# A change to a kernel

A Trainium2 kernel in raw Bass. Each change is traced through the code before it is run; then its result is given, and at the end why.

## The inputs

From the reference program:

~~~python
D_MODEL = 1024
BATCH = 1
SEQ = 512
DEPTH = 1
PLE_DIM = 256
D_FF = 2816
MLA_HEADS = 8
MLA_NOPE = 64
MLA_ROPE = 32
MLA_QK = MLA_NOPE + MLA_ROPE
MLA_V = 64
MLA_Q_RANK = 256
MLA_KV_RANK = 128
ROPE_THETA = 10000.0
DIFF_HEADS = 4
DIFF_QK = 64
DIFF_V = 2 * DIFF_QK
MIX_WIDTH = MLA_HEADS * MLA_V + DIFF_HEADS * DIFF_V
IN_SIZES = (MLA_Q_RANK, MLA_KV_RANK, MLA_ROPE,
            DIFF_HEADS * 2 * DIFF_QK, DIFF_HEADS * 2 * DIFF_QK, DIFF_HEADS * DIFF_V)
N_IN = sum(IN_SIZES)
IN_OFFSETS = [int(v) for v in np.cumsum(IN_SIZES)[:-1]]
Q_BLOCK = 128
EPS = 1e-6
CHUNK = 64
N_META = 16
HEAD_DIM = 64
ROPE_DIM = HEAD_DIM // 4
ROPE_THETA_2 = 500000.0
SB_HEADS = 8
DSA_HEADS = 8
KV_LATENT = 128
NOPE_DIM = HEAD_DIM - ROPE_DIM
IDX_HEADS = 8
IDX_DIM = 64
TOPK_MAX = 256
N_GROUPS = 4
EXP_PER_GROUP = 8
N_EXPERTS = N_GROUPS * EXP_PER_GROUP
TOP_E = 2
D_EXPERT = 512
EXPERT_BLOCK = 128
NORM_EPS = 1e-6
SB_W = SB_HEADS * HEAD_DIM
DSA_W = DSA_HEADS * HEAD_DIM
def setup_inputs(seed=0):
    out = dict(first_inputs(seed))
    for name, value in second_inputs(seed + 1).items():
        if name != "x":
            out[name + "_2"] = value
    return out
def setup_inputs(seed=0):
    import zlib
    import numpy as np
    out = dict(_drawn_inputs(seed))
    spreads = {}
    factors = {'g_ffn1': 2.9,
     'g_q_lat': 8.0,
     'g_kv_lat': 4.904,
     'g_mla_q': 8.0,
     'g_mla_k': 7.337,
     'g_diff_q': 3.609,
     'g_diff_k': 3.032,
     'g_diff_sub': 3.057,
     'g_ffn2': 3.96,
     'g_ple_in': 6.951,
     'b_ple_gate': 6.067,
     'g_ple_out': 3.373,
     'norm_mix_g_2': 3.454,
     'b_group_2': 48.168,
     'b_router_2': 41.064,
     'norm_final_g_2': 8.1,
     'norm_ffn_g_2': 8.0}
    for name, (base, spread) in spreads.items():
        noise = np.random.default_rng([zlib.crc32(name.encode()), seed]).standard_normal(out[name].shape)
        drawn = base * np.exp(spread * noise) if base else spread * noise
        out[name] = __import__('jax').numpy.asarray(drawn.astype(out[name].dtype))
    for name, factor in factors.items():
        out[name] = (out[name] * factor).astype(out[name].dtype)
    return out
~~~

## The kernel

This version passes the check below. Parts that the changes do not touch are left out, as marked.

~~~python
from contextlib import ExitStack
import numpy as np
import concourse.bass as bass
from concourse import mybir
from concourse.bass import ds
F32 = mybir.dt.float32
I32 = mybir.dt.int32
U32 = mybir.dt.uint32
ALU = mybir.AluOpType
ACT = mybir.ActivationFunctionType
AX = mybir.AxisListType.X
# ... lines 12 to 18 stand in the diff
S2 = S1 + META
FF = 2816
FT = FF // P
TOK_TILES = [(0, 128), (128, 128), (256, 128), (384, 128), (512, 16)]
TAIL0 = S2 - 32
UNCUT = META + 64
CHOICE_TILES = [(UNCUT, 128), (UNCUT + 128, 128), (UNCUT + 256, 128), (UNCUT + 384, 64)]
KEYS = tuple(lo + w for lo, w in CHOICE_TILES)
EPS = 1e-6
BIG = 1e30
MLA_SCALE = 96 ** -0.5
HEAD_SCALE = 64 ** -0.5
# ... lines 31 to 35 left out
SPILL = (2 * S2 - EXPERTS) // ROWS
PAIRS = BASE + SPILL
class Geometry:
    def __init__(self, tokens, cuts):
        self.T, self.cuts, self.n = tokens, cuts, tokens // cuts
    def psum(self, PS, bank, lo=0, hi=P):
        if self.cuts == 1:
            return PS[lo:hi, bank, 0:self.n]
        return PS[lo:hi, bank:bank + 2, 0:self.n]
    def row(self, ap):
        if self.cuts == 1:
            return ap
        return ap.rearrange("p (c n) -> p c n", c=2)
    def matmul(self, nc, PS, bank, lhsT, rhs, start, stop, lo=0, m=P):
        for c in range(self.cuts):
            last = nc.tensor.matmul(PS[lo:lo + m, bank + c, 0:self.n], lhsT,
                                    rhs[:, c * self.n:(c + 1) * self.n], start=start, stop=stop)
        return last
G1 = Geometry(S1, 1)
G2 = Geometry(S2, 2)
class Seen:
    def __init__(self):
        self.n = 0
    def after(self, k=1):
        self.n += k
        return self.n
class Ring:
    def __init__(self):
        self.next, self.loads, self.uses = 0, [0, 0], [0, 0]
    def chunk(self, dmas=1):
        s = self.next
        self.next ^= 1
        self.loads[s] += 16 * dmas
        self.uses[s] += 1
        return s, self.loads[s], self.uses[s]
    def looped(self, i, k, dmas=1):
        s = self.next ^ k
        return s, i * (16 * dmas) + (self.loads[s] + 16 * dmas), i + (self.uses[s] + 1)
    def loop_over(self, count, dmas=1):
        for s in range(2):
            self.loads[s] += 16 * dmas * count
            self.uses[s] += count
SHAPE_CONSTS = (("ident", P), ("tri", P), ("before", P), ("strict", P), ("negdiag", P), ("bd64", P), ("bd32", P),
# ... lines 79 to 95 left out
    for n, _ in GAINS[-4:]:
# ... lines 97 to 127 left out
    cos2, sin2 = np.ones((64, S2), f), np.zeros((64, S2), f)
    cos2[0:8], cos2[8:16] = np.cos(ang), np.cos(ang)
    sin2[0:8], sin2[8:16] = np.sin(ang), np.sin(ang)
    c["c_cos2"], c["c_sin2"] = np.tile(cos2, (2, 1)), np.tile(sin2, (2, 1))
# ... lines 132 to 136 left out
    c["c_cidk"] = np.tile(cid[None, :S2], (P, 1))
# ... lines 138 to 151 left out
def program(nc, I, out, dbg=None, stop=99):
    ctx = ExitStack()
    with ctx:
# ... lines 155 to 157 left out
        PS = ctx.enter_context(nc.psum_tensor("PS", [P, 8, 512], F32))
# ... lines 159 to 169 left out
        hT = at(HT0, KD, S2)
        h1 = hT[:, :, META:S2]
        xnT = at(XN0, KD, S2)
        slots = [at(WS0 + 3072 * s, 3072) for s in range(2)]
        def slot(s, off, *shape):
            return at(WS0 + 3072 * s + off, *shape)
# ... lines 176 to 180 left out
        C = {n: const(w) for n, w in SHAPE_CONSTS}
# ... lines 182 to 184 left out
        ident = C["ident"]
# ... lines 186 to 190 left out
        w_ready = [sem(f"w_ready{s}") for s in range(2)]
        w_used = [sem(f"w_used{s}") for s in range(2)]
# ... lines 193 to 195 left out
        def stage(eng, name):
            n = stage_no[name] = stage_no.get(name, 0) + 1
            eng.drain().then_inc(stage_done, 1)
            eng.wait_ge(stage_done, WORKERS * n)
# ... lines 200 to 203 left out
        def bc(ap, n):
            return ap.unsqueeze(len(ap.shape)).to_broadcast(list(ap.shape) + [n])
# ... lines 206 to 218 left out
        def after(e, s, k=1):
            count(e, s)
            return seen[e][id(s)].after(k)
        RSTD0 = WORDS - 2 * S2
        rstd, lnv = at(RSTD0, S2), at(RSTD0 + S2, S2)
        LN_EXP, SILU, SIGMOID, EXP = "natural_log_exp_and_others", "silu_and_others", "sigmoid_and_others", "exp_and_others"
# ... lines 225 to 227 left out
        def norm_front_act(act, src, squares, ready, lo=0):
# ... lines 229 to 246 left out
        def norm_pe(pe, G, squares):
            pe.wait_ge(sq_ready, after("pe", sq_ready, KD))
            G.matmul(nc, PS, 6, ones, squares[:, KD - 1, :], False, True).then_inc(ss_ready, 1)
        def norm_act(act, G, src, squares=None, row_done=None):
            if squares is not None:
                row_done()
                nc.scalar.activation(squares[:, KD - 1, :], src[:, KD - 1, :], ACT.Square).then_inc(sq_ready, 1)
            act.wait_ge(ss_ready, after("act", ss_ready))
            nc.scalar.activation(G.row(lnv[:, 0:G.T]), G.psum(PS, 6), ACT.Ln, bias=eps_col, scale=1.0 / D)
            act.drain()
            nc.scalar.activation(rstd[:, 0:G.T], lnv[:, 0:G.T], ACT.Exp, scale=-0.5).then_inc(rstd_ready, 1)
        def norm_dve(dve, G, src, gain, dest=None, signal=True):
            dest = xnT if dest is None else dest
            dve.wait_ge(rstd_ready, after("dve", rstd_ready))
            for a in range(KD):
                last = nc.vector.scalar_tensor_tensor(dest[:, a, 0:G.T], src[:, a, :], gain[:, a:a + 1],
                                                      rstd[:, 0:G.T], ALU.mult, ALU.mult)
                if signal:
                    last.then_inc(xn_ready, 1)
        def ffn_row_done(act, rnd):
            return lambda: act.wait_ge(d_taken, 9 * ((rnd + 1) * DPAIRS - 1) + DOWN_TAKES["P4"])
        def rows_added(act):
            return lambda: act.wait_ge(acc_free, 2 + count("act", acc_free))
        SQ_FFN = xnT[:, :, 0:S1]
        SQ_OUT = at(WORK0, KD, S1)
        SQ_PLE = at(WORK0 + 20000, KD, S2)
# ... lines 273 to 305 left out
        HALF = S1 // 2
# ... lines 307 to 324 left out
        MATS = 2 * FPAIRS + len(DOWN_CHUNKS)
# ... lines 326 to 339 left out
            def __init__(self):
                self.n = 0
# ... lines 342 to 559 left out
            nc.vector.tensor_tensor(wsum(m, "S1"), A(1, 0), A(1, 1), ALU.add).then_inc(weights_summed, 1)
# ... lines 561 to 736 left out
        v_ready, v_free, tables_in, wqkv_in = sems("v_ready", "v_free", "tables_in", "wqkv_in")
# ... lines 738 to 806 left out
                            last = nc.tensor.matmul(PS[:, bank, :], WQ[:, a, job["lo"]:job["lo"] + P], qlat[:, a, :],
                                                    start=a == 0, stop=a == 1)
                    else:
                        last = nc.tensor.matmul(PS[:, bank, :], WKV[:, job["lo"]:job["lo"] + P], kvlat, start=True,
                                                stop=True)
# ... lines 812 to 1025 left out
        DMIN, DSUM, DREC, DMIX = (at(WORK0 + 33824 + 32 * k, 32) for k in range(4))
# ... lines 1027 to 1039 left out
            def scores(n):
                j, h = n // 8, n % 8
                if n >= 3:
                    pe.wait_ge(p_ready, n - 2)
                nc.tensor.matmul(PS[:, n % 3, :], QT[0:96, h, j * P:(j + 1) * P], KT[0:96, h, :], start=True,
                                 stop=True).then_inc(s_ready, 1)
# ... lines 1046 to 1132 left out
            def scores(n):
                j, h = n // 4, n % 4
                if n >= 2:
                    pe.wait_ge(d_x, 2 * n - 2)
                for m in range(2):
                    rows = slice(64 * m, 64 * m + 64)
                    nc.tensor.matmul(PS[:, 2 * (n % 2) + m, :], QD[rows, h, j * P:(j + 1) * P], KDf[rows, h, :],
                                     start=True, stop=True).then_inc(d_s, 1)
# ... lines 1141 to 1242 left out
        def sub_act(act):
# ... lines 1244 to 1250 left out
            for h in range(4):
                nc.scalar.activation(RS[:, h, :], RS[:, h, :], ACT.Exp, scale=-0.5).then_inc(n_rs, 1)
# ... lines 1253 to 1277 left out
        def mix1_act(act):
# ... lines 1279 to 1284 left out
            rows = after("act", acc_free, KD) - KD
            norm_front_act(act, h1, SQ_OUT, lambda a: act.wait_ge(acc_free, 2 + rows + a + 1))
        def mix1_dve(dve):
            norm_dve(dve, G1, h1, g["g_mix"]); proj1_dve(dve); stage(dve, "dve")
            mla_heads_dve(dve); stage(dve, "dve")
            diff_heads_dve(dve); stage(dve, "dve")
            sub_dve(dve)
            first_weight_sums(dve, 1)
            residual_dve(dve, 1.0)
        pgate = at(WORK0 + 6144, 2, S1)
# ... lines 1295 to 1300 stand in the diff
            tiles = count("pe", xn_ready)
            after("pe", xn_ready, KD)
            residual_pe(pe, KD, lambda a: xnT[:, a, 0:S1], row_ready=tiles)
            norm_front_pe(pe, G2, SQ_PLE)
        def ple_act(act):
            ring = rings["act"]
            norm_act(act, G1, h1, SQ_FFN, ffn_row_done(act, 1))
            nc.scalar.preload_act_table_set(SIGMOID)
            rows = after("act", acc_free, KD) - KD
            def squared(n):
                act.wait_ge(acc_free, 2 + rows + n + 1)
                nc.scalar.activation(SQ_PLE[:, n, :], hT[:, n, :], ACT.Square).then_inc(sq_ready, 1)
            for n in range(KD):
                s, ready, use = ring.chunk()
                act.wait_ge(w_used[s], use + 1)
# ... lines 1316 to 1323 left out
        def ple_dve(dve):
            ring = rings["dve"]
            norm_dve(dve, G1, h1, g["g_ple_in"])
            with dve.Fori(0, KD // 2) as i:
                for k in range(2):
                    dve.wait_ge(pgate_ready, i * 2 + (k + 1))
                    row = h1[:, ds(i * 2 + k, 1), :]
                    nc.vector.tensor_tensor(pterm[:, k:k + 1, :], pgate[:, k:k + 1, :],
                                            pproj[:, ds(i * 2 + k, 1), :], ALU.mult).then_inc(pgate_free, 1)
                    dve.drain()
                    nc.vector.tensor_tensor(row, row, pterm[:, k:k + 1, :], ALU.add).then_inc(acc_free, 1)
# ... lines 1335 to 1337 left out
        cos2, sin2 = at(WORK0, S2), at(WORK0 + 528, S2)
        QA, KA = at(WORK0 + 1056, 4, S2), at(WORK0 + 3168, 4, S2)
        VA = at(WORK0 + 5280, 5, S1)
        QB, KB = at(WORK0 + 7840, 4, S2), at(WORK0 + 9952, 4, S2)
        VB = at(WORK0 + 12064, 5, S1)
        QI, KI = at(WORK0 + 14624, 4, S2), at(WORK0 + 16736, S2)
        CKV, KR = at(WORK0 + 17264, S2), at(WORK0 + 17792, S2)
        WI = at(WORK0 + 18320, 5, 8)
        MB = at(WORK0 + 18400, 5, S2)
        YA, YB = at(WORK0 + 21040, 4, S2), at(WORK0 + 23152, 4, S2)
        cidk = at(WORK0 + 25264, S2)
        SCR = WORK0 + 25792
        R1, R2, R3 = at(SCR, 2, S2), at(SCR + 1056, 2, S2), at(SCR + 2112, 2, S2)
        KIW, KRW, CKVW = at(SCR + 3168, KD, P), at(SCR + 4192, KD, P), at(SCR + 5216, KD, P)
        WUK, WUV = at(SCR + 6304, 4 * P), at(SCR + 6816, S1)
        WIT = at(SCR + 7536, S2)[0:8]
        ZT = at(WORK0 + 1056, KD, S2)
        WO = at(WORK0 + 5280, KD, D)
        HN = at(WORK0 + 13472, 5, D)
        OFF = dict(qa=0, ka=512, va=1024, qb=1536, ckv=2048, krope=2176, qi=2192, ki=2704, wi=2768, ga=2776, gb=3800)
        small_in, zeroed = sems("small_in", "zeroed")
        c_out, r_x, r_rot, r_out, v2_ready, v2_free = sems("c_out", "r_x", "r_rot", "r_out", "v2_ready", "v2_free")
        ck_ready, ck_out = sems("ck_ready", "ck_out", )
        b_ready, b_free = sems("b_ready", "b_free")
        credits += [(c_out, 2), (r_out, 2), (v2_free, 2), (b_free, 2)]
        W2 = I["w_in_2"].rearrange("(a p) n -> p a n", p=P)
        def w2cols(lo, n):
# ... lines 1365 to 1380 stand in the diff
            sp.dma_start(CKVW, w2cols(OFF["ckv"], P)).then_inc(small_in, 16)
            sp.dma_start(KRW[:, :, 32:40], w2cols(OFF["wi"], 8)).then_inc(small_in, 16)
            sp.dma_start(WUK.rearrange("p (h d) -> p h d", h=8)[:, :, 16:64],
# ... lines 1384 to 1406 stand in the diff
            nc.gpsimd.memset(R1[32:64, 0, :], 0.0).then_inc(tails_set, 1)
            pool.wait_ge(ck_out, 1)
            nc.gpsimd.tensor_copy(CKM.rearrange("p (h m) -> p h m", h=8), over(CKV[:, 0:META], 8)).then_inc(tails_set, 1)
        def proj2_pe(pe):
            ring = rings["pe"]
            tiles = count("pe", xn_ready)
            after("pe", xn_ready, KD)
            with pe.Fori(0, 4) as i:
# ... lines 1415 to 1434 stand in the diff
                    pe.wait_ge(r_x, i * 2 + (k + 1))
                    G2.matmul(nc, PS, 4 + 2 * k, C["rot64"], R1[:, k, :], True, True).then_inc(r_rot, 1)
            ring.loop_over(4)
            pe.wait_ge(small_in, SMALL_IN)
            for k, w in enumerate((KRW, KIW)):
                pe.wait_ge(r_out, 8 + k + 1)
                for a in range(KD):
                    last = G2.matmul(nc, PS, 2 * k, w[:, a, :], xnT[:, a, :], a == 0, a == KD - 1)
                last.then_inc(ck_ready, 1)
# ... lines 1444 to 1494 stand in the diff
                    act.wait_ge(w_used[s], use + 1)
                    nc.scalar.activation(G2.row(R1[:, k, :]), G2.psum(PS, 2 * k), ACT.Copy).then_inc(r_x, 1)
            ring.loop_over(4)
            act.wait_ge(ck_ready, 1)
            nc.scalar.activation(G2.row(WIT), G2.psum(PS, 0, 32, 40), ACT.Copy)
            nc.scalar.activation(G2.row(R1[0:32, 0, :]), G2.psum(PS, 0, 0, 32), ACT.Copy)
            act.wait_ge(tails_set, 1)
# ... lines 1502 to 1521 stand in the diff
            nc.vector.tensor_tensor(R3[:, k, :], R1[:, k, :], cos2, ALU.mult)
            dve.drain()
# ... lines 1524 to 1548 stand in the diff
        CHOSEN = [at(SCR + 7700 + sum(KEYS[:s]), KEYS[s]) for s in range(len(KEYS))]
        choice_made, masks_in, tail_masks_in = sems("choice_made", "masks_in", "tail_masks_in")
        NQ = len(CHOICE_TILES)
        x_s, x_r, x_acc = sems("x_s", "x_r", "x_acc")
        PARTS = {1: (0, 384, 144), 2: (1, 256, 272), 3: (2, 128, 400), 4: (3, 256, 272), 5: (4, 0, 256)}
        KEY_TILE = {1: 3, 2: 2, 3: 1, 4: 0, 5: 0}
        STEPS, EG = 21, S2 // 2
# ... lines 1556 to 1558 left out
        nones = at(SCR + 2656, P)
# ... lines 1560 to 1562 left out
        def unit(u):
            i, part = (u - 1) // 5, (u - 1) % 5 + 1
            _, q0, n = PARTS[part]
# ... lines 1566 to 1569 left out
            return at(off, 2, n)
        def zbanks(u):
            return PS[0:META, 0:2, 0:64] if u == 0 else PS[:, 2 * (u % 2):2 * (u % 2) + 2, 0:unit(u)[4]]
# ... lines 1573 to 1592 stand in the diff
                if part > 3:
                    continue
                pool.wait_ge(t_zc, u + 1)
# ... lines 1596 to 1600 left out
        def stick_pe(pe):
            def z(u):
                if u >= 2:
                    pe.wait_ge(t_a, u - 1)
                if u == 0:
                    for k in range(2):
                        rows = slice(64 * k, 64 * k + 64)
# ... lines 1608 to 1618 left out
                for k in range(2):
                    rows = slice(64 * k, 64 * k + 64)
# ... lines 1621 to 1652 left out
            def values(u):
# ... lines 1654 to 1657 left out
                for k in range(2):
# ... lines 1659 to 1661 left out
                    if part == 1:
                        nc.tensor.matmul(PS[to, 5, 0:META], VA[0:META, 4, i * P + 64 * k:i * P + 64 * k + 64],
# ... lines 1664 to 1666 left out
                    last = nc.tensor.matmul(PS[to, 4, q0:q0 + w], v, a[:, 0:w], start=part == 1, stop=True,
                                            skip_group_check=True)
                    if w < n:
# ... lines 1670 to 1686 stand in the diff
                i, part, _, _, _ = unit(u)
                if part == 1:
                    return
                t, c = i // 2, i % 2
                for a in (2 * part - 4, 2 * part - 3):
                    last = nc.tensor.matmul(PS[:, 5, META:META + EG], slot(s, 0, KD, 2 * P)[:, a, t * P:(t + 1) * P],
                                            xnT[:, a, EG * c:EG * c + EG], start=False, stop=a == KD - 1,
# ... lines 1694 to 1711 stand in the diff
                act.wait_ge(t_z, u + 1)
                if u > 5:
# ... lines 1714 to 1716 left out
                nc.scalar.activation(e, e, ACT.Exp, scale=-1.0)
                act.drain()
                nc.scalar.activation(e, e, ACT.Ln, bias=1.0).then_inc(t_ln, 1)
            def weights(u):
# ... lines 1721 to 1724 left out
                n = unit(u)[4]
                if u > 3:
# ... lines 1727 to 1751 stand in the diff
                    nc.scalar.activation(YA[:, i, 0:S1], PS[:, 4, :], ACT.Copy)
                    nc.scalar.activation(YA[:, i, S1:S2], PS[:, 5, 0:META], ACT.Copy)
                    nc.scalar.activation(GA0[:, i // 2, EG * (i % 2):EG * (i % 2) + EG], PS[:, 5, META:META + EG],
                                         ACT.Copy).then_inc(t_ofree, 1)
            nc.scalar.preload_act_table_set(EXP)
        def select_dve(dve):
            for j in range(NQ):
                m, keys = CHOICE_TILES[j][1], KEYS[j]
                sc, wk, nb, m8 = CHOSEN[j][0:m], WK[0:m, 0:keys], NB[0:m, 0:keys], M8[0:m]
                yield select_step(j, 0)
                nc.vector.tensor_scalar(nb, cidk[0:m, 0:keys], C["cidq"][0:m, j:j + 1], -BIG, ALU.is_gt, ALU.mult)
                dve.drain()
                for h in range(8):
                    n = 4 * j + h // 2
                    yield select_step(j, 1 + h)
                    dve.wait_ge(x_r, sum(1 for cj, pair, _ in CHUNKS if 4 * cj + pair <= n))
                    nc.vector.scalar_tensor_tensor(sc, RL[n % 3][0:m, h % 2, 0:keys], WI[0:m, j, h:h + 1],
                                                   nb if h == 0 else sc, ALU.mult, ALU.add).then_inc(x_acc, 1)
                    dve.drain()
                for r in range(TOPK // 8):
                    src = wk if r else sc
                    yield select_step(j, 9 + 2 * r)
                    nc.vector.max(m8, src)
                    dve.drain()
                    yield select_step(j, 10 + 2 * r)
                    nc.vector.match_replace(out=wk, in_to_replace=m8, in_values=src, imm_value=-3e38)
                    dve.drain()
                yield select_step(j, 41)
                nc.vector.tensor_tensor(wk, wk, sc, ALU.is_equal)
                dve.drain()
                yield select_step(j, 42)
                nc.vector.scalar_tensor_tensor(sc, wk, -BIG, nb, ALU.mult, ALU.add).then_inc(choice_made, 1)
                dve.drain()
        def masks_sp(sp):
            for s in range(NQ):
                sp.wait_ge(choice_made, s + 1)
                head = P - UNCUT
                if s < 3:
                    sp.dma_start(MB[UNCUT:P, s, 0:KEYS[s] - UNCUT + 16], CHOSEN[s][0:head, 0:KEYS[s] - UNCUT + 16]
                                 ).then_inc(masks_in, 16)
                    sp.dma_start(MB[0:UNCUT, s + 1, 0:KEYS[s]], CHOSEN[s][head:P]).then_inc(masks_in, 16)
                else:
# ... lines 1794 to 1818 stand in the diff
        PM = at(SCR + 7416, 2, P)
        PSF = PS.rearrange("p b n -> p (b n)")
# ... lines 1821 to 1854 left out
        def dsa_pe(pe):
            def scores_of_two(p):
                pair = (2 * p, 2 * p + 1)
# ... lines 1858 to 1861 left out
                if j < 4:
                    for part in range(1 if j < 3 else 2):
                        for n in pair:
                            h, bank = E_UNITS[n][1], main_bank(n)
                            rows = slice(64 * (h % 2), 64 * (h % 2) + 64)
# ... lines 1867 to 2030 left out
        READY = UNITS.index((0, 0))
# ... lines 2032 to 2329 left out
        def out_act(act):
# ... lines 2331 to 2337 left out
            for n, (k, t, half) in enumerate(HN_JOBS):
# ... lines 2339 to 2353 left out
                nc.scalar.activation(C5["rs"][0:w, t:t + 1], C5["ss"][0:w, t:t + 1], ACT.Ln, bias=eps_col[0:w],
                                     scale=1.0 / D)
                act.drain()
                nc.scalar.activation(C5["rs"][0:w, t:t + 1], C5["rs"][0:w, t:t + 1], ACT.Exp, scale=-0.5).then_inc(rs5, 1)
# ... lines 2358 to 2384 left out
        def mix2_sp(sp):
            proj2_sp(sp)
            gates_sp(sp)
            sp.wait_ge(stage_done, WORKERS * (PROJ2_STAGE + 2))
            sp.dma_start(WO, I["w_o_2"].rearrange("(a p) n -> p a n", p=P)).then_inc(wo_in, 16)
        def mix2_pool(pool):
# ... lines 2391 to 2415 stand in the diff
        RG0 = WS0
        XT_, HH, HTT = at(RG0, D), at(RG0 + 2048, S1), at(RG0 + 3072, S1)
        SG2, GROW = at(RG0 + 4096, S1), at(RG0 + 5120, D)
# ... lines 2419 to 2448 left out
        EBF, EBI, PAIRS_F, PAIRS_I = small(2, SPILL + 1), small(2, SPILL + 1, dt=I32), small(2), small(2, dt=I32)
        IDX, IDY = small(1, dt=I32), small(1, dt=I32)
        CG = [at(base + 2 * D * n, 2, D) for base in (XN0, WORK0 + 8192) for n in range(2)]
# ... lines 2452 to 2490 left out
            nc.tensor.matmul(PS[:, 0, 0:192], C["before"], columns, start=True, stop=False)
# ... lines 2492 to 2501 left out
        def route_dve(dve):
# ... lines 2503 to 2512 left out
            G, EG = LG[:, :, 0:4], LG[:, :, 4:36].rearrange("p t (g e) -> p t g e", g=4)
# ... lines 2514 to 2952 left out
    I = {n: nc.dram_tensor(n, a.shape, F32, kind="ExternalInput").ap() for n, a in arrays.items()}
# ... lines 2954 to 2970 left out
~~~

## The check

Each version is built for the chip and then run in the instruction-level simulator with its race detector on. The run must end, and the outputs must be finite and agree with the reference within bounds. A version can fail by a data race, a semaphore race, a deadlock, NaN or inf, wrong values, a read of memory that it has not written, or a refusal by the build. The simulator fills memory that was never written with NaN and refuses most reads of bytes that still belong to an earlier tile. The race detector takes semaphore waits and drains, with what follows from them, as order. Queue order serves between TensorE's matmuls and transposes, except in the row-tile case below; on another engine it does not order a compute instruction's write after an earlier compute instruction's read, whatever the distance. It also counts as data races, when nothing orders them, two engines on one PSUM bank and 32-partition quadrant, reads included; two matmuls from different row tiles of one tiling mode into one bank and quadrant; and two Pool instructions in which different Q7 cores both read or both write the same 16 partitions, the cores being counted from each operand's start partition. A wait on an engine's compute instruction covers its earlier compute instructions. Most reads of SBUF or PSUM bytes last written under another tensor's name are refused, padding included.

## Change 1, to the kernel above

~~~diff
--- before.py
+++ after.py
@@ -12,7 +12,7 @@
 P = 128
 D = 1024
 MLA_STAGE = 2
-PROJ2_STAGE = 3
+PROJ2_STAGE = 2
 KD = D // P
 S1 = 512
 META = 16
@@ -1295,6 +1295,8 @@
         pterm = at(WORK0 + 7168, 2, S1)
         pgate_ready, = sems("pgate_ready")
         def ple_sp(sp):
+            sp.dma_start(cos2, I["c_cos2"]).then_inc(tables_in, 16)
+            sp.dma_start(sin2, I["c_sin2"]).then_inc(tables_in, 16)
             residual_sp(sp, "w_ple_gate", KD)
         def ple_pe(pe):
             norm_pe(pe, G1, SQ_FFN)
@@ -1365,16 +1367,13 @@
             return W2[:, :, lo:lo + n]
         def proj2_sp(sp):
             ring = rings["sp"]
-            def head_weights(c):
+            def head_weights(name, n):
                 s, ready, use = ring.chunk()
                 sp.wait_ge(w_used[s], use)
-                sp.dma_start(slot(s, 0, KD, P), w2cols(OFF["ka" if c % 2 else "qa"] + c // 2 * P, P)).then_inc(w_ready[s], 16)
-            for c in range(2):
-                head_weights(c)
+                sp.dma_start(slot(s, 0, KD, P), w2cols(OFF[name] + n * P, P)).then_inc(w_ready[s], 16)
+            head_weights("qb", 0)
+            head_weights("qi", 0)
             sp.wait_ge(zeroed, 1)
-            sp.dma_start(cos2, I["c_cos2"]).then_inc(small_in, 16)
-            sp.dma_start(sin2, I["c_sin2"]).then_inc(small_in, 16)
-            sp.dma_start(cidk, I["c_cidk"]).then_inc(small_in, 16)
             for half in range(2):
                 sp.dma_start(KRW[:, :, 64 * half:64 * half + 16], w2cols(OFF["krope"], 16)).then_inc(small_in, 16)
                 sp.dma_start(KIW[:, :, 64 * half:64 * half + 64], w2cols(OFF["ki"], 64)).then_inc(small_in, 16)
@@ -1384,23 +1383,30 @@
                          I["w_uk_2"].rearrange("h c d -> c h d")).then_inc(small_in, 16)
             sp.dma_start(WUV.rearrange("p (h d) -> p h d", h=8),
                          I["w_uv_2"].rearrange("h c d -> c h d")).then_inc(small_in, 16)
-            for c in range(2, 8):
-                head_weights(c)
-            with sp.Fori(0, 4) as i:
-                for k in range(2):
-                    s, ready, use = ring.looped(i, k)
-                    sp.wait_ge(w_used[s], use)
-                    sp.dma_start(slot(s, 0, KD, P), W2[:, :, ds(i * P + (OFF["qb"], OFF["qi"])[k], P)]).then_inc(w_ready[s], 16)
-            ring.loop_over(4)
+            sp.dma_start(cidk, I["c_cidk"]).then_inc(small_in, 16)
+            for n in range(1, 4):
+                head_weights("qb", n)
+                head_weights("qi", n)
+            for n in range(4):
+                head_weights("qa", n)
+                head_weights("ka", n)
             for c in range(2):
                 s, ready, use = ring.chunk()
                 sp.wait_ge(w_used[s], use)
                 sp.dma_start(slot(s, 0, KD, 256), w2cols(OFF["va"] + 256 * c, 256)).then_inc(w_ready[s], 16)
-        SMALL_IN = 16 * 11
+        SMALL_IN = 16 * 9
         VBD, CKM = at(SCR + 9300, S1), at(SCR + 7400, P)
         V_TILES = [(CKV[:, META + P * t:META + P * t + P], P) for t in range(4)]
         V_TILES += [(CKV[:, 0:META], META), (CKM, P)]
-        V2_JOBS = 10 + len(CHOICE_TILES) + len(V_TILES)
+        VA_JOBS = [(c, t) for c in range(2) for t in range(len(TOK_TILES))]
+        V2_JOBS = 1 + len(VA_JOBS) + len(V_TILES)
+        HEAD_TILES = 8
+        PROJ_STEPS = HEAD_TILES - 1 + len(VA_JOBS) + len(V_TILES)
+        WI_COLS = 400
+        def head_bank(n):
+            return 2 * ((n + 1) % 2)
+        def value_bank(k):
+            return (2 if k <= 1 + len(VA_JOBS) else 4) + k % 2
         tails_set, = sems("tails_set")
         def proj2_pool(pool):
             pool.wait_ge(r_out, 2 + 7)
@@ -1415,20 +1421,10 @@
                 for k in range(2):
                     s, ready, use = ring.looped(i, k)
                     pe.wait_ge(w_ready[s], ready)
-                    pe.wait_ge(c_out, i * 2 + (k + 1))
+                    pe.wait_ge(r_out, i * 2 + (k + 1))
                     for a in range(KD):
                         if k == 0:
                             pe.wait_ge(xn_ready, tiles + a + 1)
-                        last = G2.matmul(nc, PS, 2 * k, slot(s, 0, KD, P)[:, a, :], xnT[:, a, :], a == 0, a == KD - 1)
-                    last.then_inc(w_used[s], 1)
-            ring.loop_over(4)
-            pe.wait_ge(c_out, 10)
-            with pe.Fori(0, 4) as i:
-                for k in range(2):
-                    s, ready, use = ring.looped(i, k)
-                    pe.wait_ge(w_ready[s], ready)
-                    pe.wait_ge(r_out, i * 2 + (k + 1))
-                    for a in range(KD):
                         last = G2.matmul(nc, PS, 2 * k, slot(s, 0, KD, P)[:, a, :], xnT[:, a, :], a == 0, a == KD - 1)
                     last.then_inc(w_used[s], 1)
                 for k in range(2):
@@ -1444,51 +1440,69 @@
             for k in range(2):
                 pe.wait_ge(r_x, 8 + k + 1)
                 G2.matmul(nc, PS, 4 + 2 * k, C["rot64"], R1[:, k, :], True, True).then_inc(r_rot, 1)
+            for t, (lo, w) in enumerate(CHOICE_TILES):
+                last = nc.tensor.matmul(PS[0:w, 5, WI_COLS + 8 * t:WI_COLS + 8 * t + 8], WIT[:, lo:lo + w], ident[0:8, 0:8],
+                                        start=True, stop=True)
+            after("pe", v2_free)
+            last.then_inc(v2_ready, 1)
             for a in range(KD):
                 last = G2.matmul(nc, PS, 0, CKVW[:, a, :], xnT[:, a, :], a == 0, a == KD - 1)
             last.then_inc(ck_ready, 1)
-            for c in range(2):
+            def head_tile(n):
                 s, ready, use = ring.chunk()
                 pe.wait_ge(w_ready[s], ready)
-                for t, (lo, w) in enumerate(TOK_TILES):
-                    k = after("pe", v2_free)
-                    pe.wait_ge(v2_free, k)
-                    strips = 1 if w == P else 2
-                    for a in range(KD):
-                        for m in range(strips):
-                            cols = slice(m * P, m * P + 256 // strips)
-                            last = nc.tensor.matmul(PS[32 * m:32 * m + w, 2 + (k - 1) % 2, 0:256 // strips],
-                                                    xnT[:, a, lo:lo + w], slot(s, 0, KD, 256)[:, a, cols],
-                                                    start=a == 0, stop=a == KD - 1)
-                    last.then_inc(v2_ready, 1)
-                pe.drain().then_inc(w_used[s], 1)
-            for t, (lo, w) in enumerate(CHOICE_TILES):
+                pe.wait_ge(c_out, n + 1)
+                for a in range(KD):
+                    last = G2.matmul(nc, PS, head_bank(n), slot(s, 0, KD, P)[:, a, :], xnT[:, a, :], a == 0, a == KD - 1)
+                last.then_inc(w_used[s], 1)
+            def keys_up():
+                pe.wait_ge(ck_out, 1)
+                pe.wait_ge(r_out, 12)
+                for pair in range(4):
+                    pe.wait_ge(b_free, pair + 1)
+                    G2.matmul(nc, PS, 4 + 2 * (pair % 2), WUK[:, pair * P:(pair + 1) * P], CKV, True, True).then_inc(b_ready, 1)
+            def index_scores(step):
+                for c in chunks_in(step):
+                    index_scores_pe(pe, c)
+            def value_tile(c, t):
+                lo, w = TOK_TILES[t]
                 k = after("pe", v2_free)
                 pe.wait_ge(v2_free, k)
-                if t == 0:
-                    pe.wait_ge(ck_out, 1)
-                nc.tensor.matmul(PS[0:w, 2 + (k - 1) % 2, 0:8], WIT[:, lo:lo + w], ident[0:8, 0:8], start=True,
-                                 stop=True).then_inc(v2_ready, 1)
-            pe.wait_ge(tails_set, 2)
-            for lhsT, w in V_TILES:
+                strips = 1 if w == P else 2
+                for a in range(KD):
+                    for m in range(strips):
+                        cols = slice(m * P, m * P + 256 // strips)
+                        last = nc.tensor.matmul(PS[32 * m:32 * m + w, value_bank(k), 0:256 // strips],
+                                                xnT[:, a, lo:lo + w], slot(value_slot, 0, KD, 256)[:, a, cols],
+                                                start=a == 0, stop=a == KD - 1)
+                last.then_inc(v2_ready, 1)
+            def latent_value_tile(lhsT, w):
                 k = after("pe", v2_free)
                 pe.wait_ge(v2_free, k)
-                nc.tensor.matmul(PS[0:w, 2 + (k - 1) % 2, :], lhsT, WUV, start=True,
-                                 stop=True).then_inc(v2_ready, 1)
-            pe.wait_ge(r_out, 12)
-            for pair in range(4):
-                pe.wait_ge(b_free, pair + 1)
-                G2.matmul(nc, PS, 4 + 2 * (pair % 2), WUK[:, pair * P:(pair + 1) * P], CKV, True, True).then_inc(b_ready, 1)
+                nc.tensor.matmul(PS[0:w, value_bank(k), :], lhsT, WUV, start=True, stop=True).then_inc(v2_ready, 1)
+            head_tile(0)
+            keys_up()
+            head_tile(1)
+            pe.wait_ge(b_free, 6)
+            index_scores(0)
+            for n in range(2, HEAD_TILES):
+                head_tile(n)
+                index_scores(n - 1)
+            pe.wait_ge(c_out, 2 + HEAD_TILES - 1)
+            for v, (c, t) in enumerate(VA_JOBS):
+                if t == 0:
+                    value_slot, ready, use = ring.chunk()
+                    pe.wait_ge(w_ready[value_slot], ready)
+                value_tile(c, t)
+                if t == len(TOK_TILES) - 1:
+                    pe.drain().then_inc(w_used[value_slot], 1)
+                index_scores(HEAD_TILES - 1 + v)
+            pe.wait_ge(tails_set, 2)
+            for v, (lhsT, w) in enumerate(V_TILES):
+                latent_value_tile(lhsT, w)
+                index_scores(HEAD_TILES - 1 + len(VA_JOBS) + v)
         def proj2_act(act):
             ring = rings["act"]
-            with act.Fori(0, 4) as i:
-                for k in range(2):
-                    s, ready, use = ring.looped(i, k)
-                    act.wait_ge(w_used[s], use + 1)
-                    nc.scalar.activation(G2.row((KA if k else QA)[:, ds(i, 1), :].rearrange("p a n -> p (a n)")),
-                                         G2.psum(PS, 2 * k), ACT.Copy,
-                                         scale=1.0 if k else HEAD_SCALE).then_inc(c_out, 1)
-            ring.loop_over(4)
             with act.Fori(0, 4) as i:
                 for k in range(2):
                     s, ready, use = ring.looped(i, k)
@@ -1502,20 +1516,44 @@
             nc.scalar.activation(G2.row(R1[64:P, 0, :]), G2.psum(PS, 0, 64, P), ACT.Copy).then_inc(r_x, 1)
             act.wait_ge(ck_ready, 2)
             nc.scalar.activation(G2.row(R1[:, 1, :]), G2.psum(PS, 2), ACT.Copy).then_inc(r_x, 1)
+            act.wait_ge(v2_ready, after("act", v2_ready))
+            whole = len(CHOICE_TILES) - 1
+            nc.scalar.activation(WI[:, 0:whole, :], PS[:, 5, WI_COLS:WI_COLS + 8 * whole].rearrange("p (t h) -> p t h", h=8),
+                                 ACT.Copy)
+            rest = CHOICE_TILES[whole][1]
+            nc.scalar.activation(WI[0:rest, whole, :], PS[0:rest, 5, WI_COLS + 8 * whole:WI_COLS + 8 * whole + 8],
+                                 ACT.Copy).then_inc(v2_free, 1)
             act.wait_ge(ck_ready, 3)
             nc.scalar.activation(G2.row(CKV), G2.psum(PS, 0), ACT.Copy).then_inc(ck_out, 1)
+            nc.scalar.preload_act_table_set(LN_EXP)
+            def head_tile(n):
+                s, ready, use = ring.chunk()
+                act.wait_ge(w_used[s], use + 1)
+                nc.scalar.activation(G2.row((KA if n % 2 else QA)[:, n // 2, :]), G2.psum(PS, head_bank(n)), ACT.Copy,
+                                     scale=1.0 if n % 2 else HEAD_SCALE).then_inc(c_out, 1)
+            def positive(step):
+                for c in chunks_in(step):
+                    index_positive_act(act, c)
+            head_tile(0)
+            for n in range(1, HEAD_TILES):
+                head_tile(n)
+                positive(n - 1)
             ring.chunk(), ring.chunk()
-            jobs = [(w, VA[0:w, t, 256 * c:256 * c + 256], 256) for c in range(2) for t, (lo, w) in enumerate(TOK_TILES)]
-            jobs += [(w, WI[0:w, t, :], 8) for t, (lo, w) in enumerate(CHOICE_TILES)]
-            jobs += [(w, (VB[0:w, t, :] if t < 5 else VBD), S1) for t, (lhsT, w) in enumerate(V_TILES)]
-            for w, dest, n in jobs:
+            for v, (c, t) in enumerate(VA_JOBS):
+                w, dest = TOK_TILES[t][1], VA[0:TOK_TILES[t][1], t, 256 * c:256 * c + 256]
                 k = after("act", v2_ready)
                 act.wait_ge(v2_ready, k)
-                if w < P and n == 256:
-                    nc.scalar.activation(dest[:, 0:P], PS[0:w, 2 + (k - 1) % 2, 0:P], ACT.Copy)
-                    nc.scalar.activation(dest[:, P:n], PS[32:32 + w, 2 + (k - 1) % 2, 0:P], ACT.Copy).then_inc(v2_free, 1)
-                    continue
-                nc.scalar.activation(dest, PS[0:w, 2 + (k - 1) % 2, 0:n], ACT.Copy).then_inc(v2_free, 1)
+                if w < P:
+                    nc.scalar.activation(dest[:, 0:P], PS[0:w, value_bank(k), 0:P], ACT.Copy)
+                    nc.scalar.activation(dest[:, P:256], PS[32:32 + w, value_bank(k), 0:P], ACT.Copy).then_inc(v2_free, 1)
+                else:
+                    nc.scalar.activation(dest, PS[:, value_bank(k), 0:256], ACT.Copy).then_inc(v2_free, 1)
+                positive(HEAD_TILES - 1 + v)
+            for v, (lhsT, w) in enumerate(V_TILES):
+                k = after("act", v2_ready)
+                act.wait_ge(v2_ready, k)
+                nc.scalar.activation(VB[0:w, v, :] if v < 5 else VBD, PS[0:w, value_bank(k), :], ACT.Copy).then_inc(v2_free, 1)
+                positive(HEAD_TILES - 1 + len(VA_JOBS) + v)
         def rope2_dve(dve, k, wait, dest):
             dve.wait_ge(r_rot, wait)
             nc.vector.tensor_tensor(G2.row(R2[:, k, :]), G2.psum(PS, 4 + 2 * k), G2.row(sin2), ALU.mult)
@@ -1524,25 +1562,31 @@
             nc.vector.tensor_tensor(dest, R2[:, k, :] if len(dest.shape) == 2 else R2[:, k:k + 1, :],
                                     R3[:, k, :] if len(dest.shape) == 2 else R3[:, k:k + 1, :],
                                     ALU.add).then_inc(r_out, 1)
-        def proj2_dve(dve):
+        def proj2_dve(dve, selection):
             ring = rings["dve"]
-            dve.wait_ge(small_in, SMALL_IN)
-            ring.loop_over(4)
+            dve.wait_ge(tables_in, 48 + 32)
             with dve.Fori(0, 4) as i:
                 for k in range(2):
                     rope2_dve(dve, k, i * 2 + (k + 1), (QI if k else QB)[:, ds(i, 1), :])
             ring.loop_over(4)
             for k, dest in enumerate((KR, KI)):
                 rope2_dve(dve, k, 8 + k + 1, dest)
+            ring.loop_over(4)
             ring.chunk(), ring.chunk()
             dve.drain()
             for pair in range(4):
                 dve.wait_ge(b_ready, pair + 1)
                 nc.vector.tensor_tensor(G2.row(KB[:, pair, :]), G2.psum(PS, 4 + 2 * (pair % 2)), G2.row(KR),
                                         ALU.add).then_inc(b_free, 1)
-            dve.wait_ge(v2_free, 2 + V2_JOBS)
-            by_head = VBD.rearrange("p (h d) -> p h d", h=8)
-            nc.vector.tensor_tensor(by_head, by_head, bc(C["bd16"], 64), ALU.mult)
+            dve.wait_ge(small_in, SMALL_IN)
+            nc.vector.memset(nones, -1.0)
+            nc.vector.tensor_scalar(MB[0:UNCUT, 0, 0:META + P], cidk[0:UNCUT, 0:META + P], C["cidq"][0:UNCUT, NQ:NQ + 1], -BIG,
+                                    ALU.is_gt, ALU.mult)
+            for s in range(3):
+                nc.vector.memset(MB[0:UNCUT, s + 1, KEYS[s]:KEYS[s] + UNCUT - META], -BIG)
+            dve.wait_ge(v2_free, 2 + 1)
+            dve.drain()
+            selection.until(PROJ_STEPS - 1)
         RL = [at(WORK0 + 23152, 2, S2), at(WORK0 + 24208, 2, S2), at(RSTD0, 2, S2)]
         GA0 = at(WORK0 + 17264, 2, S2)
         WK, NB, M8 = at(WORK0, S2), at(WORK0 + 528, S2), at(WORK0 + 18360, 8)
@@ -1573,20 +1617,50 @@
         def softs(u):
             return SPT4[0:META] if u == 0 else soft(*unit(u)[:2])
         TILE_OPS = 43
-        OP_COST = [0.16 + 0.00104 * n for n in KEYS]
+        OP_COST = [0.25 + 0.00104 * n for n in KEYS]
+        STEP_TIME = [0.0] + [3.6] * (HEAD_TILES - 2) + [3.5 if t < 4 else 1.8 for c, t in VA_JOBS] + [0.9] * len(V_TILES)
+        STEP_TIME += [0.5] + [(2.0, 3.2, 4.2, 3.4, 3.0)[(u - 1) % 5] for u in range(1, STEPS)]
+        STEP_ENDS = [sum(STEP_TIME[:s + 1]) for s in range(len(STEP_TIME))]
         def select_step(j, op):
-            return int(STEPS * (sum(OP_COST[:j]) + OP_COST[j] * op / TILE_OPS) / sum(OP_COST))
-        CHUNKS = [(j, pair, c) for j in range(NQ) for pair in range(4) for c in range(1 if KEYS[j] <= 512 else 2)]
+            begins = TILE_OPS * sum(OP_COST[:j]) + OP_COST[j] * op
+            return sum(1 for end in STEP_ENDS[:-1] if end <= begins)
+        CUTS = (1, 2, 2, 3)
+        CHUNKS = [(j, pair, c) for j in range(NQ) for pair in range(4) for c in range(CUTS[j])]
         def chunk_keys(j, c):
-            return (0, KEYS[j]) if KEYS[j] <= 512 else (264 * c, 264)
+            w = KEYS[j] // CUTS[j]
+            return c * w, w
+        def chunk_columns(c):
+            j, _, part = CHUNKS[c]
+            lo = 256 * (c % 2)
+            return slice(lo, lo + chunk_keys(j, part)[1])
         def chunk_step(j, pair):
             n = 4 * j + pair
             if n < 3:
                 return 0
             freed = select_step((n - 3) // 4, 2 + 2 * ((n - 3) % 4))
             return freed + 1 if select_step(j, 1 + 2 * pair) > freed else freed
-        def chunks_in(u):
-            return [c for c, (j, pair, _) in enumerate(CHUNKS) if chunk_step(j, pair) == u]
+        def chunks_in(step):
+            return [c for c, (j, pair, _) in enumerate(CHUNKS) if chunk_step(j, pair) == step]
+        def index_scores_pe(pe, c):
+            j, pair, part = CHUNKS[c]
+            lo, w = chunk_keys(j, part)
+            if c > 1:
+                pe.wait_ge(x_r, c - 1)
+            first, m = CHOICE_TILES[j]
+            for k in range(2):
+                rows = slice(64 * k, 64 * k + 64)
+                last = nc.tensor.matmul(PS[0:m, 6 + k, chunk_columns(c)], QI[rows, pair, first:first + m],
+                                        KI[rows, lo:lo + w], start=True, stop=True)
+            last.then_inc(x_s, 1)
+        def index_positive_act(act, c):
+            j, pair, part = CHUNKS[c]
+            n = 4 * j + pair
+            lo, w = chunk_keys(j, part)
+            act.wait_ge(x_s, c + 1)
+            if n >= 3:
+                act.wait_ge(x_acc, 2 * n - 4)
+            m = CHOICE_TILES[j][1]
+            nc.scalar.activation(RL[n % 3][0:m, :, lo:lo + w], PS[0:m, 6:8, chunk_columns(c)], ACT.Relu).then_inc(x_r, 1)
         def stick_pool(pool):
             for u in range(1, STEPS):
                 i, part, kt, q0, n = unit(u)
@@ -1670,17 +1744,6 @@
                         last = nc.tensor.matmul(PS[to, 5, 0:META], v, a[:, w:n], start=False, stop=True,
                                                 skip_group_check=True)
                 last.then_inc(t_av, 1)
-            def scores(c):
-                j, pair, part = CHUNKS[c]
-                lo, w = chunk_keys(j, part)
-                if c > 0:
-                    pe.wait_ge(x_r, c)
-                first, m = CHOICE_TILES[j]
-                for k in range(2):
-                    rows = slice(64 * k, 64 * k + 64)
-                    last = nc.tensor.matmul(PS[0:m, 6 + k, 0:w], QI[rows, pair, first:first + m], KI[rows, lo:lo + w],
-                                            start=True, stop=True)
-                last.then_inc(x_s, 1)
             s, ready, use = rings["pe"].chunk()
             pe.wait_ge(w_ready[s], ready)
             def early_gate(u):
@@ -1694,18 +1757,21 @@
                                             skip_group_check=True)
                 if part == 5 and c == 1:
                     last.then_inc(w_used[s] if t else block_done, 1)
+            pe.wait_ge(c_out, 2 + HEAD_TILES)
             z(0)
             z(1)
             for u in range(STEPS):
                 later(u)
+                if u == 1:
+                    pe.wait_ge(v2_free, 2 + V2_JOBS)
                 if u > 0:
                     early_gate(u)
                 if u + 2 < STEPS:
                     z(u + 2)
                 if u > 0:
                     values(u)
-                for c in chunks_in(u):
-                    scores(c)
+                for c in chunks_in(PROJ_STEPS + u):
+                    index_scores_pe(pe, c)
         def stick_act(act):
             def softplus(u):
                 e = softs(u)
@@ -1727,25 +1793,15 @@
                     act.wait_ge(t_av, u - 3)
                 nc.scalar.activation(AT[u % 3][:, 0:2 * n].rearrange("p (k n) -> p k n", k=2), zbanks(u),
                                      ACT.Exp).then_inc(t_a, 1)
-            def positive(c):
-                j, pair, part = CHUNKS[c]
-                n = 4 * j + pair
-                lo, w = chunk_keys(j, part)
-                act.wait_ge(x_s, c + 1)
-                if n >= 3:
-                    act.wait_ge(x_acc, 2 * n - 4)
-                m = CHOICE_TILES[j][1]
-                nc.scalar.activation(RL[n % 3][0:m, :, lo:lo + w], PS[0:m, 6:8, 0:w], ACT.Relu).then_inc(x_r, 1)
             rings["act"].chunk()
-            nc.scalar.preload_act_table_set(LN_EXP)
             softplus(0)
             softplus(1)
             for u in range(STEPS):
                 weights(u)
                 if u + 2 < STEPS:
                     softplus(u + 2)
-                for c in chunks_in(u):
-                    positive(c)
+                for c in chunks_in(PROJ_STEPS + u):
+                    index_positive_act(act, c)
                 if u > 0 and u % 5 == 0:
                     i = u // 5 - 1
                     act.wait_ge(t_av, u)
@@ -1794,25 +1850,27 @@
                     sp.dma_start(MB[UNCUT:P, s, :], CHOSEN[s][0:head]).then_inc(tail_masks_in, 16)
                     for m in range(4):
                         sp.dma_start(MB[32 * m:32 * m + 32, 4, :], CHOSEN[s][32:64]).then_inc(tail_masks_in, 16)
-        def stick_dve(dve):
+        class Selection:
+            def __init__(self, dve):
+                self.ops = select_dve(dve)
+                self.due = next(self.ops)
+            def until(self, step):
+                while self.due is not None and self.due <= step:
+                    self.due = next(self.ops, None)
+        def stick_dve(dve, selection):
             def soft_sum(u):
                 dve.wait_ge(t_ln, u + 1)
                 e = softs(u)
                 nc.vector.scalar_tensor_tensor(e, zbanks(u), 0.0, e, ALU.max, ALU.add).then_inc(t_sp, 1)
-            nc.vector.memset(nones, -1.0)
-            nc.vector.tensor_scalar(MB[0:UNCUT, 0, 0:META + P], cidk[0:UNCUT, 0:META + P], C["cidq"][0:UNCUT, NQ:NQ + 1], -BIG,
-                                    ALU.is_gt, ALU.mult)
-            for s in range(3):
-                nc.vector.memset(MB[0:UNCUT, s + 1, KEYS[s]:KEYS[s] + UNCUT - META], -BIG)
-            dve.drain()
-            selection = select_dve(dve)
-            due = next(selection)
             soft_sum(0)
             for u in range(STEPS):
                 if u + 1 < STEPS:
                     soft_sum(u + 1)
-                while due is not None and due <= u:
-                    due = next(selection, None)
+                if u == 0:
+                    dve.wait_ge(v2_free, 2 + V2_JOBS)
+                    by_head = VBD.rearrange("p (h d) -> p h d", h=8)
+                    nc.vector.tensor_tensor(by_head, by_head, bc(C["bd16"], 64), ALU.mult)
+                selection.until(PROJ_STEPS + u)
         PX = [at(WORK0 + 1056, 8, S2), at(SCR, 8, S2)]
         PTX, OS, MT = at(SCR + 4224, 3, S1), at(SCR + 5760, 2, S1), at(SCR + 6784, 2, 2 * P)
         XMIN, XSUM, RSUM = at(SCR + 7296, 40), at(SCR + 7336, 40), at(SCR + 7376, 40)
@@ -2391,25 +2449,27 @@
             for t in (KRW, WUK):
                 nc.gpsimd.memset(t, 0.0)
             pool.drain().then_inc(zeroed, 1)
-            proj2_pool(pool); stage(pool, "pool")
+            proj2_pool(pool)
             stick_pool(pool)
             dsa_pool(pool); stage(pool, "pool")
             stage(pool, "pool"); stage(pool, "pool")
         def mix2_pe(pe):
-            norm_pe(pe, G2, SQ_PLE); proj2_pe(pe); stage(pe, "pe")
+            norm_pe(pe, G2, SQ_PLE); proj2_pe(pe)
             stick_pe(pe)
             dsa_pe(pe); stage(pe, "pe")
             gates_pe(pe); stage(pe, "pe")
             out_pe(pe); stage(pe, "pe")
         def mix2_act(act):
-            norm_act(act, G2, hT, SQ_PLE, rows_added(act)); proj2_act(act); stage(act, "act")
+            norm_act(act, G2, hT, SQ_PLE, rows_added(act)); proj2_act(act)
             stick_act(act)
             dsa_act(act); stage(act, "act")
             gates_act(act); stage(act, "act")
             out_act(act); stage(act, "act")
         def mix2_dve(dve):
-            norm_dve(dve, G2, hT, g["norm_mix_g_2"]); proj2_dve(dve); stage(dve, "dve")
-            stick_dve(dve)
+            norm_dve(dve, G2, hT, g["norm_mix_g_2"])
+            selection = Selection(dve)
+            proj2_dve(dve, selection)
+            stick_dve(dve, selection)
             dsa_dve(dve); stage(dve, "dve")
             gates_dve(dve); stage(dve, "dve")
             out_dve(dve); stage(dve, "dve")
~~~

### Trace

**Step 1. Hunks in order.**
- `PROJ2_STAGE` goes from 3 to 2.
- `ple_sp` now issues the `cos2` and `sin2` loads on `tables_in`.
- `proj2_sp` loads weights in the order qb/qi, then qa/ka, then va. `SMALL_IN` falls from 11 to 9 DMAs.
- New helpers: `head_bank`, `value_bank`, `PROJ_STEPS`, `WI_COLS = 400`.
- `proj2_pe` puts the four weight-index transposes in bank 5, then runs head tiles, `keys_up`, value tiles and index scores in banks 6 and 7.
- `proj2_act` mirrors this, with one pair of WI copies and `index_positive_act`.
- `proj2_dve` starts the selection and waits for `tables_in` 80.
- `CUTS`, `chunk_columns` and `index_scores_pe` replace the old `scores`, with column halves at 0 and 256 and a wait of `x_r >= c - 1`.
- `stick_*` loses its own score code. The `VBD` mask moves into u = 0.
- `mix2_*` drops one stage on all four workers.

**Step 2. Counts.** `small_in`: KRW/KIW give 4, CKVW 1, the wi columns 1, WUK 1, WUV 1 and cidk 1, total 9. `SMALL_IN = 16 * 9` agrees. Each of the four workers loses one `stage`, and `PROJ2_STAGE + 2` falls from 5 to 4, so the WO wait still names the stage that closes dsa, provided mix1 contributes three. The four workers stay equal in the printed lines.

**Step 3. Table loads in `ple_sp`.** They write WORK0 to WORK0+1056 with no wait of their own. What the second FFN and the `pproj` projection hold there stands in omitted lines, so whether an earlier reader is ordered before them cannot be decided from the print.

**Step 4. Head tile banks.** `head_bank(0)` = 2 and `head_bank(1)` = 0. Tile 0 writes banks 2,3. Their last reader is ACT's copy into `R1[:, 1]`, which raises `r_x` to 10, and PE waited `r_x >= 8 + 2`. Tile 1 writes banks 0,1, where ACT read CKV; `keys_up` first executes `pe.wait_ge(ck_out, 1)`. Tile 7 waits `c_out >= 8`, that is credit 2 plus six copies, so tile 5 in the same banks has been read. These banks hold.

**Step 5. The WI transposes in bank 5.** Does anything else use bank 5 then? PE's tail issues, for k = 0, `G2.matmul(nc, PS, 4 + 2 * k, C["rot64"], R1[:, k, :] ...)`. G2 has `cuts` 2 and n = 264, so this fills banks 4 and 5, columns 0:264, and raises `r_rot` to 9. DVE's `rope2_dve(dve, 0, 9, KR)` then reads `G2.psum(PS, 4)`, banks 4 and 5, all partitions, and signals through `r_out`. PE continues with k = 1: wait `r_x >= 10`, write banks 6,7. The next instruction is the matmul to `PS[0:w, 5, 400 + 8 * t : ...]`.

PE's waits in between are on `r_x` only, which ACT raises from its copy of banks 2,3. ACT's chain there is `ck_ready` 2, with no wait on the DVE read. The first PE wait that covers the KR rope is `pe.wait_ge(r_out, 12)` in `keys_up`, after the transposes. So DVE's read of bank 5 for KR and PE's write of bank 5 for WI are unordered. The columns, 0:264 against 400:432, are disjoint, but the Trainium skill's PSUM page says that two engines collide per bank and 32-partition quadrant even at disjoint columns. The check counts the same thing.

**Step 6. ACT's read of WI.** ACT reads `PS[:, 5, WI_COLS:...]` after `v2_ready` 1. That wait does not include the DVE read of bank 5 either, so this is a second unordered pair, read against read.

**Step 7. Index scores, first trips.** `chunk_step` gives 0 for n < 3, and `CUTS[0]` = 1, so `chunks_in(0)` begins with c = 0, 1, 2. KEYS[0] = 80 + 128 = 208.
- c = 0: no wait; PE writes banks 6,7, columns 0:208, `x_s` = 1.
- c = 1: `if c > 1` is false, so no wait; PE writes banks 6,7, columns 256:464, `x_s` = 2.
- c = 2: waits `x_r >= 1`, writes columns 0:208 again.

ACT's `index_positive_act(0)` waits `x_s >= 1` and reads `PS[0:128, 6:8, 0:208]`. Is PE's c = 1 ordered with that read? There is no PE wait between c = 0 and c = 1, and ACT does not wait for `x_s` 2. At c = 2, PE knows only that chunk 0 was read, while ACT may be reading chunk 1 in the same two banks. The old `if c > 0: pe.wait_ge(x_r, c)` excluded this.

A middle trip, j = 1: c = 5 waits `x_r >= 4`, so chunk 3 has been read and chunk 4's read may be open. The last, j = 3, has three parts of KEYS[3]/3 = 528/3 = 176 columns and the same gap of one chunk. The halves protect bytes, not the bank.

**Step 8. Could the run stop earlier?** `value_tile` k = 2 waits `v2_free >= 2`, met by the credit; k = 3 needs the WI copy, which ACT makes before any head tile. DVE's first b-pair waits `b_ready` 1, which PE raises after `ck_out` 1 and `r_out` 12, and DVE has given ten outputs by then. `b_free >= 6` needs all four pairs. Pool's `r_out >= 9` needs seven rope outputs, before ACT needs `tails_set` 1. For n = 3, ACT waits `x_acc >= 2`, which DVE gives from tile j = 0 pair 0. No cycle appears.

**Step 9. Buffers.** `WK` and `NB` lie over `cos2` and `sin2`; DVE alone reads those and drains before the selection. `RL[2]` lies on `rstd`; its reader `norm_dve` precedes rope outputs on which PE, and through it ACT, has waited. `keys_up` in bank 5 follows ACT's WI copy through `ck_out`. None of these opens a read of unwritten bytes.

**Step 10. Weighing.** The bank 5 pair in step 5 comes first, and the index-score pairs in step 7 follow on every schedule, since no semaphore orders them. Values would probably be right in the simulator, because the columns never overlap, and no deadlock was found. The forecast is a PSUM bank conflict reported as a data race, first on bank 5 or else on banks 6 and 7. The unseen occupants of WORK0 could only add another race.

Verdict before the run: it fails with a data race (chance of passing: 5 in 100).

### Result

The version failed with a data race.

~~~text
PsumBankConflict: PSUM bank conflict (core 0): DVE READ(PS) and the earlier PE WRITE(PS) both use PSUM bank 5, partitions 0-31, and nothing orders them: the earlier instruction is PE instruction #2928 and engine DVE is only synchronized with PE instructions through #2923.
Prior Instruction I-4223 :  PE Matmult out=[dt.float32@PS_set+2976:[[4096, 128], [1, 8]]] in=[dt.float32@M_set+14592:[[53200, 8], [1, 8]], dt.float32@M_set+50176:[[53200, 8], [1, 128]]] start_tensor_calc=True stop_tensor_calc=True tile_size=(32, 128) tile_position=(0, 0) 
Current Instruction I-10451 : DVE TensorTensor wait:S[r_rot]>=9 out=[dt.float32@M_set+43360:[[53200, 128], [1, 528]]] in=[dt.float32@PS_set+2048:[[4096, 128], [512, 2], [1, 264]], dt.float32@M_set+17040:[[53200, 128], [1, 528]]] op=AluOpType.mult 
~~~

## Trying a fix

Step 5 named this pair. `PS_set+2976` is 5 * 512 + 416, the t = 2 transpose at `WI_COLS` 400; the DVE instruction, `r_rot` at 9, reads banks 4 and 5 for KR. PE needs `r_out` 2 + 8 + 1. Step 7's `c - 1` slip is mended too.

~~~diff
--- before.py
+++ after.py
@@ -1441,4 +1441,5 @@
                 pe.wait_ge(r_x, 8 + k + 1)
                 G2.matmul(nc, PS, 4 + 2 * k, C["rot64"], R1[:, k, :], True, True).then_inc(r_rot, 1)
+            pe.wait_ge(r_out, 2 + 8 + 1)
             for t, (lo, w) in enumerate(CHOICE_TILES):
                 last = nc.tensor.matmul(PS[0:w, 5, WI_COLS + 8 * t:WI_COLS + 8 * t + 8], WIT[:, lo:lo + w], ident[0:8, 0:8],
@@ -1645,6 +1646,6 @@
             j, pair, part = CHUNKS[c]
             lo, w = chunk_keys(j, part)
-            if c > 1:
-                pe.wait_ge(x_r, c - 1)
+            if c > 0:
+                pe.wait_ge(x_r, c)
             first, m = CHOICE_TILES[j]
             for k in range(2):
~~~

The KR output follows DVE's bank 5 read, so PE's transposes, and ACT's read behind `v2_ready`, now come after it. `x_r >= c` puts each score write after ACT's preceding read of banks 6 and 7. DVE needs only the earlier `r_rot` 9, and ACT meets each chunk after work PE has already issued, so no cycle appears. The remaining risk is a buffer or stage count in left-out lines that the removed barrier used to protect. Chance of passing: 80 in 100.

The patched version passed the check.

The run confirms that the two waits together pass; the patched version was not run on a chip. The patch cures the conflicts on bank 5 and on banks 6 and 7 by order. It gives up the overlap of a score write with ACT's previous read, so the halves at columns 0 and 256 no longer serve one, and PE now waits for KR before the CKV matmuls in banks 0 and 1. The `x_r` line was not tested alone. The forecast's remaining risk was a guess at left-out lines.

## Why change 1 failed

The deciding rule is bank × quadrant: the stated check and the Trainium skill's PSUM page both count two engines there as a conflict, even at disjoint columns. Before the change the small transposes went to banks 2 and 3 as `v2` jobs, PE's next write to bank 5 stood behind `r_out` 12, and `x_r >= c` closed each score read.

A chip can be harmed too: the PSUM page says such an overlap raises `PSUM_COLLISION` and mostly gives colliding readers wrong data. Whether the two overlap in time there was not run.

The trace in hindsight. Step 5 decided it, and it holds. Steps 6 and 7 hold by the printed lines as well, though the message reports neither: the first run stopped at the bank 5 pair of step 5. The patched version closes all three, steps 5 and 6 with one wait and step 7 with the old count. Step 3 rested on left-out lines, and step 2's stage count on a proviso about mix1, which `mix1_dve` supports with its three printed stages. The patched version leaves the table loads and the stage numbers as the change made them and passed, so neither was a fault under this check.

To carry over. When a change puts a small result or a second column half into spare columns of a PSUM bank, check that every other engine's access to that bank and quadrant is ordered by a wait, since disjoint columns do not separate them. When a PSUM buffer that one engine writes and another reads is split in halves and its wait relaxed by one, check that the halves lie in different banks or different quadrants.
